# Moving the feed-forward down-weight block sums from VectorE to accumulating GpSimd DMAs

A Trainium2 kernel in raw Bass, reviewed for correctness before it was run.

## The reference

~~~python
import math
import jax, jax.numpy as jnp
from jax import lax
import numpy as np
D_MODEL = 1024
BATCH = 1
SEQ = 512
DEPTH = 2
N_EVEN = (DEPTH + 1) // 2
N_ODD = DEPTH // 2
RMS_EPS = 1e-6
D_FF = 2816
MAX_POS_OFFSET = 1024
GLA_HEADS = 4
GLA_DK = 128
GLA_DV = 256
GLA_QK = GLA_HEADS * GLA_DK
GLA_V = GLA_HEADS * GLA_DV
GLA_GATE_RANK = 16
GLA_GATE_NORMALIZER = 16.0
GLA_CHUNK = 64
SSM_HEADS = 16
SSM_HEADDIM = 64
SSM_DINNER = SSM_HEADS * SSM_HEADDIM
SSM_GROUPS = 4
SSM_DSTATE = 128
SSM_CONV = 4
SSM_CHUNK = 64
SSM_CONV_DIM = SSM_DINNER + 2 * SSM_GROUPS * SSM_DSTATE
AB_SPLITS = (GLA_QK, GLA_QK, GLA_V, GLA_V, GLA_GATE_RANK, SSM_DINNER, SSM_CONV_DIM, SSM_HEADS)
AB_IN = sum(AB_SPLITS)
AB_CAT = GLA_V + SSM_DINNER
MLA_HEADS = 8
MLA_Q_RANK = 384
MLA_KV_RANK = 256
MLA_NOPE = 128
MLA_ROPE = 64
MLA_V = 128
MLA_QK = MLA_NOPE + MLA_ROPE
MLA_DOWN = MLA_Q_RANK + MLA_KV_RANK + MLA_ROPE
ROPE_THETA = 10000.0
ATTN_BLOCK = 128
kernel_name = "hybrid_gla_ssd_mla_macaron"
def rmsnorm(x, w):
    xf = x.astype(jnp.float32)
    y = xf * lax.rsqrt(jnp.mean(xf * xf, axis=-1, keepdims=True) + RMS_EPS)
    return (y * w.astype(jnp.float32)).astype(x.dtype)
def swiglu(h, w_gate, w_up, w_down):
    return (jax.nn.silu(h @ w_gate) * (h @ w_up)) @ w_down
def gla_chunked(q, k, v, log_a):
    b_, t, h, dk = q.shape
    dv = v.shape[-1]
    nc = t // GLA_CHUNK
    f32 = jnp.float32
    def chunks(u):
        return u.astype(f32).reshape(b_, nc, GLA_CHUNK, h, u.shape[-1]).transpose(1, 0, 3, 2, 4)
    qc, kc, vc = chunks(q), chunks(k), chunks(v)
    bc = jnp.cumsum(chunks(log_a), axis=-2)
    causal = jnp.tril(jnp.ones((GLA_CHUNK, GLA_CHUNK), dtype=bool))[:, :, None]
    def step(state, inp):
        qi, ki, vi, bi = inp
        b_last = bi[:, :, -1:, :]
        o_inter = jnp.einsum('bhik,bhkv->bhiv', qi * jnp.exp(bi), state)
        decay = jnp.exp(jnp.where(causal, bi[:, :, :, None, :] - bi[:, :, None, :, :], -jnp.inf))
        scores = jnp.einsum('bhik,bhijk->bhij', qi, decay * ki[:, :, None, :, :])
        o = o_inter + jnp.einsum('bhij,bhjv->bhiv', scores, vi)
        k_dec = ki * jnp.exp(b_last - bi)
        state = state * jnp.exp(b_last)[:, :, 0, :, None] + jnp.einsum('bhjk,bhjv->bhkv', k_dec, vi)
        return state, o
    s0 = jnp.zeros((b_, h, dk, dv), f32)
    _, out = lax.scan(step, s0, (qc, kc, vc, bc))
    return out.transpose(1, 0, 3, 2, 4).reshape(b_, t, h, dv).astype(v.dtype)
def segsum(a):
    n = a.shape[-1]
    cs = jnp.cumsum(a, axis=-1)
    mask = jnp.tril(jnp.ones((n, n), dtype=bool))
    return jnp.where(mask, cs[..., :, None] - cs[..., None, :], -jnp.inf)
def ssd_chunked(x, a, bm, cm):
    b_, t, h, p = x.shape
    g, n = bm.shape[-2:]
    r = h // g
    c = t // SSM_CHUNK
    l = SSM_CHUNK
    x = x.reshape(b_, c, l, g, r, p)
    a = a.reshape(b_, c, l, g, r).transpose(0, 3, 4, 1, 2)
    bm = bm.reshape(b_, c, l, g, n)
    cm = cm.reshape(b_, c, l, g, n)
    a_cum = jnp.cumsum(a, axis=-1)
    decay_in = jnp.exp(segsum(a))
    cb = jnp.einsum('bclgn,bcsgn->bgcls', cm, bm)
    y_diag = jnp.einsum('bgrcls,bcsgrp->bclgrp', cb[:, :, None] * decay_in, x)
    decay_states = jnp.exp(a_cum[..., -1:] - a_cum).transpose(0, 3, 4, 1, 2)
    states = jnp.einsum('bcsgn,bcsgrp->bcgrpn', bm, x * decay_states[..., None])
    states = jnp.concatenate([jnp.zeros_like(states[:, :1]), states], axis=1)
    chunk_decay = jnp.exp(segsum(jnp.pad(a_cum[..., -1], ((0, 0), (0, 0), (0, 0), (1, 0)))))
    states = jnp.einsum('bgrzc,bcgrpn->bzgrpn', chunk_decay, states)[:, :-1]
    y_off = jnp.einsum('bclgn,bcgrpn->bclgrp', cm, states) * jnp.exp(a_cum).transpose(0, 3, 4, 1, 2)[..., None]
    return (y_diag + y_off).reshape(b_, t, h, p)
def causal_depthwise_conv(u, w, bias):
    ch = u.shape[-1]
    out = lax.conv_general_dilated(u, w[:, None, :].astype(u.dtype), window_strides=(1,),
                                   padding=[(SSM_CONV - 1, 0)], dimension_numbers=('NWC', 'WIO', 'NWC'),
                                   feature_group_count=ch)
    return out + bias.astype(u.dtype)
def gla_ssd_mixer(h, w_in, gla_w_gate2, gla_b_gate2, gla_norm_w, conv_w, conv_b, dt_bias, a_log,
                  d_skip, ssm_norm_w, w_out):
    f32 = jnp.float32
    b_, t, _ = h.shape
    points, acc = [], 0
    for s in AB_SPLITS[:-1]:
        acc += s
        points.append(acc)
    q, k, v, g, a_low, z, xbc, dt = jnp.split(h @ w_in, points, axis=-1)
    q = q.reshape(b_, t, GLA_HEADS, GLA_DK) * (GLA_DK ** -0.5)
    k = k.reshape(b_, t, GLA_HEADS, GLA_DK)
    v = v.reshape(b_, t, GLA_HEADS, GLA_DV)
    log_a = jax.nn.log_sigmoid((a_low @ gla_w_gate2 + gla_b_gate2).astype(f32)) / GLA_GATE_NORMALIZER
    o = gla_chunked(q, k, v, log_a.reshape(b_, t, GLA_HEADS, GLA_DK))
    o = rmsnorm(o, gla_norm_w) * jax.nn.silu(g.reshape(b_, t, GLA_HEADS, GLA_DV))
    o_gla = o.reshape(b_, t, GLA_V)
    xbc = jax.nn.silu(causal_depthwise_conv(xbc, conv_w, conv_b))
    xs, bm, cm = jnp.split(xbc, [SSM_DINNER, SSM_DINNER + SSM_GROUPS * SSM_DSTATE], axis=-1)
    dt = jax.nn.softplus(dt.astype(f32) + dt_bias.astype(f32))
    a = -jnp.exp(a_log.astype(f32))
    xs = xs.reshape(b_, t, SSM_HEADS, SSM_HEADDIM).astype(f32)
    y = ssd_chunked(xs * dt[..., None], dt * a,
                    bm.reshape(b_, t, SSM_GROUPS, SSM_DSTATE).astype(f32),
                    cm.reshape(b_, t, SSM_GROUPS, SSM_DSTATE).astype(f32))
    y = y + d_skip.astype(f32)[:, None] * xs
    y = y.reshape(b_, t, SSM_DINNER) * jax.nn.silu(z.astype(f32))
    gs = SSM_DINNER // SSM_GROUPS
    y = rmsnorm(y.reshape(b_, t, SSM_GROUPS, gs), ssm_norm_w.reshape(SSM_GROUPS, gs))
    y = y.reshape(b_, t, SSM_DINNER).astype(h.dtype)
    return jnp.concatenate([o_gla, y], axis=-1) @ w_out
def apply_rope(u, cos, sin):
    u1, u2 = jnp.split(u, 2, axis=-1)
    return jnp.concatenate([u1 * cos - u2 * sin, u2 * cos + u1 * sin], axis=-1).astype(u.dtype)
def mla_mixer(h, positions, w_down, q_norm_w, w_uq, kv_norm_w, w_ukv, w_o):
    f32 = jnp.float32
    b_, t, _ = h.shape
    cq, ckv, k_rope = jnp.split(h @ w_down, [MLA_Q_RANK, MLA_Q_RANK + MLA_KV_RANK], axis=-1)
    q = (rmsnorm(cq, q_norm_w) @ w_uq).reshape(b_, t, MLA_HEADS, MLA_QK)
    q_nope, q_rope = q[..., :MLA_NOPE], q[..., MLA_NOPE:]
    kv = (rmsnorm(ckv, kv_norm_w) @ w_ukv).reshape(b_, t, MLA_HEADS, MLA_NOPE + MLA_V)
    k_nope, v = kv[..., :MLA_NOPE], kv[..., MLA_NOPE:]
    inv_freq = ROPE_THETA ** (-jnp.arange(0, MLA_ROPE, 2, dtype=f32) / MLA_ROPE)
    ang = positions.astype(f32)[..., None] * inv_freq
    cos, sin = jnp.cos(ang), jnp.sin(ang)
    q_rope = apply_rope(q_rope, cos[:, :, None, :], sin[:, :, None, :])
    k_rope = apply_rope(k_rope, cos, sin)
    scale = MLA_QK ** -0.5
    outs = []
    for start in range(0, t, ATTN_BLOCK):
        end = start + ATTN_BLOCK
        s = (jnp.einsum('bqhd,bkhd->bhqk', q_nope[:, start:end], k_nope[:, :end])
             + jnp.einsum('bqhd,bkd->bhqk', q_rope[:, start:end], k_rope[:, :end])).astype(f32) * scale
        mask = (start + jnp.arange(ATTN_BLOCK))[:, None] >= jnp.arange(end)[None, :]
        p = jax.nn.softmax(jnp.where(mask, s, -jnp.inf), axis=-1).astype(v.dtype)
        outs.append(jnp.einsum('bhqk,bkhd->bqhd', p, v[:, :end]))
    o = jnp.concatenate(outs, axis=1).reshape(b_, t, MLA_HEADS * MLA_V)
    return o @ w_o
def setup_inputs(seed: int = 0) -> dict:
    key = jax.random.key(seed)
    keys = list(jax.random.split(key, 64))
    f32 = jnp.float32
    def nk():
        return keys.pop()
    def w(shape, fan_in):
        return jax.random.normal(nk(), shape, f32) * (fan_in ** -0.5)
    def gain(shape):
        return 1.0 + 0.05 * jax.random.normal(nk(), shape, f32)
    def bias(shape, s=0.02):
        return s * jax.random.normal(nk(), shape, f32)
    d, fdim = D_MODEL, D_FF
    x = jax.random.normal(nk(), (BATCH, SEQ, D_MODEL), f32)
    positions = (jax.random.randint(nk(), (BATCH, 1), 0, MAX_POS_OFFSET, dtype=jnp.int32)
                 + jnp.arange(SEQ, dtype=jnp.int32)[None, :])
    dt0 = jnp.exp(jax.random.uniform(nk(), (N_EVEN, SSM_HEADS), f32, math.log(1e-3), math.log(1e-1)))
    dt_bias = dt0 + jnp.log(-jnp.expm1(-dt0))
    a_log = jnp.log(jax.random.uniform(nk(), (N_EVEN, SSM_HEADS), f32, 1.0, 16.0))
    return {
        "x": x,
        "positions": positions,
        "ffn1_pre_norm": gain((DEPTH, d)),
        "ffn1_w_gate": w((DEPTH, d, fdim), d),
        "ffn1_w_up": w((DEPTH, d, fdim), d),
        "ffn1_w_down": w((DEPTH, fdim, d), fdim),
        "ffn1_post_norm": gain((DEPTH, d)),
        "mix_pre_norm": gain((DEPTH, d)),
        "mix_post_norm": gain((DEPTH, d)),
        "ffn2_pre_norm": gain((DEPTH, d)),
        "ffn2_w_gate": w((DEPTH, d, fdim), d),
        "ffn2_w_up": w((DEPTH, d, fdim), d),
        "ffn2_w_down": w((DEPTH, fdim, d), fdim),
        "ffn2_post_norm": gain((DEPTH, d)),
        "ab_w_in": w((N_EVEN, d, AB_IN), d),
        "gla_w_gate2": w((N_EVEN, GLA_GATE_RANK, GLA_QK), GLA_GATE_RANK),
        "gla_b_gate2": bias((N_EVEN, GLA_QK), 0.1),
        "gla_norm": gain((N_EVEN, GLA_DV)),
        "ssm_conv_w": w((N_EVEN, SSM_CONV, SSM_CONV_DIM), SSM_CONV),
        "ssm_conv_b": bias((N_EVEN, SSM_CONV_DIM)),
        "ssm_dt_bias": dt_bias,
        "ssm_a_log": a_log,
        "ssm_d": 1.0 + 0.1 * jax.random.normal(nk(), (N_EVEN, SSM_HEADS), f32),
        "ssm_norm": gain((N_EVEN, SSM_DINNER)),
        "ab_w_out": w((N_EVEN, AB_CAT, d), AB_CAT),
        "mla_w_down": w((N_ODD, d, MLA_DOWN), d),
        "mla_q_norm": gain((N_ODD, MLA_Q_RANK)),
        "mla_w_uq": w((N_ODD, MLA_Q_RANK, MLA_HEADS * MLA_QK), MLA_Q_RANK),
        "mla_kv_norm": gain((N_ODD, MLA_KV_RANK)),
        "mla_w_ukv": w((N_ODD, MLA_KV_RANK, MLA_HEADS * (MLA_NOPE + MLA_V)), MLA_KV_RANK),
        "mla_w_o": w((N_ODD, MLA_HEADS * MLA_V, d), MLA_HEADS * MLA_V),
    }
def reference(x, positions, ffn1_pre_norm, ffn1_w_gate, ffn1_w_up, ffn1_w_down, ffn1_post_norm,
              mix_pre_norm, mix_post_norm, ffn2_pre_norm, ffn2_w_gate, ffn2_w_up, ffn2_w_down,
              ffn2_post_norm, ab_w_in, gla_w_gate2, gla_b_gate2, gla_norm, ssm_conv_w, ssm_conv_b,
              ssm_dt_bias, ssm_a_log, ssm_d, ssm_norm, ab_w_out, mla_w_down, mla_q_norm, mla_w_uq,
              mla_kv_norm, mla_w_ukv, mla_w_o):
    for i in range(DEPTH):
        f = swiglu(rmsnorm(x, ffn1_pre_norm[i]), ffn1_w_gate[i], ffn1_w_up[i], ffn1_w_down[i])
        x = x + 0.5 * rmsnorm(f, ffn1_post_norm[i])
        h = rmsnorm(x, mix_pre_norm[i])
        j = i // 2
        if i % 2 == 0:
            m = gla_ssd_mixer(h, ab_w_in[j], gla_w_gate2[j], gla_b_gate2[j], gla_norm[j], ssm_conv_w[j],
                              ssm_conv_b[j], ssm_dt_bias[j], ssm_a_log[j], ssm_d[j], ssm_norm[j], ab_w_out[j])
        else:
            m = mla_mixer(h, positions, mla_w_down[j], mla_q_norm[j], mla_w_uq[j], mla_kv_norm[j],
                          mla_w_ukv[j], mla_w_o[j])
        x = x + rmsnorm(m, mix_post_norm[i])
        f = swiglu(rmsnorm(x, ffn2_pre_norm[i]), ffn2_w_gate[i], ffn2_w_up[i], ffn2_w_down[i])
        x = x + 0.5 * rmsnorm(f, ffn2_post_norm[i])
    return x
_drawn_inputs = setup_inputs
def setup_inputs(seed=0):
    import zlib
    import numpy as np
    out = dict(_drawn_inputs(seed))
    spreads = {}
    factors = {'gla_b_gate2': 3.225, 'gla_norm': 2.99, 'mla_q_norm': 2.867, 'ssm_conv_b': 3.346}
    for name, (base, spread) in spreads.items():
        noise = np.random.default_rng([zlib.crc32(name.encode()), seed]).standard_normal(out[name].shape)
        drawn = base * np.exp(spread * noise) if base else spread * noise
        out[name] = __import__('jax').numpy.asarray(drawn.astype(out[name].dtype))
    for name, factor in factors.items():
        out[name] = (out[name] * factor).astype(out[name].dtype)
    return out
~~~

## The kernel before

This version passed the check below.

Parts that the change does not touch are left out, as marked.

~~~python
from contextlib import ExitStack
import numpy as np
import concourse.bass as bass
from concourse import mybir
F32 = mybir.dt.float32
F32R = mybir.dt.float32r
I32 = mybir.dt.int32
U8 = mybir.dt.uint8
ALU = mybir.AluOpType
ACT = mybir.ActivationFunctionType
AX_X = mybir.AxisListType.X
ds = bass.ds
P = 128
T = 512
NC = T // P
D = 1024
DK = D // P
F = 2816
FT = F // P
EPS = 1e-6
N_FFN = 4
N_SUB = 6
EVEN, ODD = 1, 4
GH, GDV = 4, 256
RANK = 16
SPANS = (64, 32, 16, 8, 4, 2, 1)
SH, SV, SG = 16, 64, 4
A_LOW, A_LOW_AGAIN, DT_ROWS = 64, 96, 64
AHEAD = 7
MH, QR, KR, ROPE = 8, 3, 2, 64
RAW = 4
RING, INNER = 6, 4
TAIL = 4
FFN_OF = {0: 0, 2: 1, 3: 2, 5: 3}
FIRST = ("gate_up0", "qk_small", "gate_up1", "gate_up2", "latent", "gate_up3")
LAST = ("down0", "even_out", "down1", "down2", "odd_out", "down3")
SCORE_SCALE = (P + ROPE) ** -0.5
PAIRS = FT // 2
GROUPS = (PAIRS + 1) // 2
HALF_T = T // 2
# ... lines 41 to 45 left out
DOWN = plan_down()
DOWN_AT = {item: n for n, item in enumerate(DOWN)}
WEIGHT_ROW = {"M1": 0, "M3": 2, "M2": 3}
SUM_ROW = {"M5": 0, "M7": 1, "M6": 2, "M4": 3}
UNIT = {"M1": 0, "M5": 1, "M6": 2, "M4": 0, "M2": 1, "M7": 2, "M3": 3}
BANK = {"M1": 6, "M2": 6, "M6": 2, "M7": 2, "M4": 2, "M5": 4, "M3": 4}
PHASE_A = 3 * GROUPS
E1_AFTER, V_AFTER, U2_AFTER = [DOWN_AT[name, GROUPS - 1] for name in ("M1", "M5", "M6")]
C22_AFTER, C12_AFTER, C21_AFTER = [DOWN_AT[name, GROUPS - 1] for name in ("M7", "M3", "M4")]
REFINED_AFTER = [3 + 17 * j // 10 for j in range(PAIRS)]
JOB_PAIRS = (6, 2)
RELOAD_AFTER = [max(0, REFINED_AFTER[j] - 5) for j in range(PAIRS)]
ROUND = 1.5 * 2 ** 23
TURN_1 = 6.28125
TURN_2 = float(np.float32(round((2 * np.pi - TURN_1) * 2 ** 20) / 2 ** 20))
TURN = (TURN_1, TURN_2, 2 * np.pi - TURN_1 - TURN_2)
PI_BELOW = float(np.nextafter(np.float32(np.pi), np.float32(0)))
# ... lines 63 to 121 left out
def build_trunk(nc, dram, sums, spilled, out):
# ... lines 123 to 129 left out
    with ExitStack() as ctx:
        def sb(name, shape, dt=F32):
            return ctx.enter_context(nc.sbuf_tensor(name, shape, dt))
        def sem(name):
            return ctx.enter_context(nc.semaphore(name))
        def parts(*shapes):
            with ExitStack() as inner:
                return [inner.enter_context(nc.sbuf_tensor(name, [P, rows, width], dt)) for name, rows, width, dt in shapes]
# ... lines 138 to 159 left out
        AROWS = 2 * FT
# ... lines 161 to 188 left out
        def squares_before(b, what, c):
            if b == 0:
                return 2 * c + 2
            if b - 1 in FFN_OF:
                order = ["E0", "E1", "F0", "F1", "X0", "X1", "E2", "E3", "F2", "X2", "F3", "X3"]
                if b == N_SUB:
# ... lines 195 to 200 left out
            return 8 + 16 * (b - 1) + NC + sum(2 if name[0] == "X" else 1 for name in at)
        chunks_before = [sum(1 if r in FFN_OF else NC - 1 for r in range(s)) for s in range(N_SUB)]
        def pair(j):
            return rows(a_split, 4 * j, 4)
        spare_rows = a_rows.rearrange("p (j r) t -> p j r t", r=4)
        silu_rows = [rows(a_rows, 4 * b + 3) for b in range(2)]
        job_rows = [spare_rows[:, JOB_PAIRS[b]:JOB_PAIRS[b] + 4, 3, :] for b in range(2)]
        first_raw, second_raw = rows(extra, 0, 2), rows(extra, 2, 2)
        back = [rows(normed, 2 * q, 2) for q in range(4)]
# ... lines 210 to 214 left out
        V_ROWS, G_ROWS, Q, K, LOG_A, SMALL = 0, 8, 16, 20, 24, 28
        CAT_HEAD, CAT_GROUP = (30, 34, 0, 8), (4, 12, None, 20)
        Z_ROWS = (28, 29, 42, 43)
# ... lines 218 to 225 left out
        HALF_P = P // 2
        MASKS = len(SPANS) * HALF_P + P
# ... lines 228 to 257 left out
        SPARE_ROWS = (12, 12, 28, 16)
# ... lines 259 to 265 left out
        QN, QROPE, KN, VT, KROPE_RAW = 0, 8, 12, 20, 27
        LATENT_BLOCK = (QR, QR + 1, None, 0, 1, 2)
# ... lines 268 to 275 left out
        SCORE_GROUPS = (((3, 0, 0),), ((2, 0, 1), (0, 3 * P, 2)), ((1, 0, 3),))
        PROBS_AT = {3: 0, 2: T, 0: T + 3 * P, 1: 2 * T}
        SCORE_BANKS = ((2, 3, 4), (5, 6, 7))
# ... lines 279 to 285 left out
        ps = ctx.enter_context(nc.psum_tensor("ps", [P, 8, T], F32))
# ... lines 287 to 293 left out
        x_in = [sem(f"x_in{c}") for c in range(NC)]
        consts_made, gain_row_in, gain_spread = sem("consts_made"), sem("gain_row_in"), sem("gain_spread")
        raw_in = [sem(f"raw_in{r}") for r in range(RAW)]
        hi_done, lo_done = sem("hi_done"), sem("lo_done")
        slot_done, chunk_done = sem("slot_done"), sem("chunk_done")
        square_done = sem("square_done")
        update0_done, update1_done = sem("update0_done"), sem("update1_done")
        meanf_ready, rf_ready = sem("meanf_ready"), sem("rf_ready")
        x_ready = sem("x_ready")
        meanx_ready, rx_ready = sem("meanx_ready"), sem("rx_ready")
        normed_ready, turned = sem("normed_ready"), sem("turned")
        h_hi_ready, h_lo_ready = sem("h_hi_ready"), sem("h_lo_ready")
        sums_ready, mean_ready, rstd_col_ready = sem("sums_ready"), sem("mean_ready"), sem("rstd_col_ready")
        diag_ready, spread_ready, rstd_ready = sem("diag_ready"), sem("spread_ready"), sem("rstd_ready")
        silu_done = sem("silu_done")
        a_ready = sem("a_ready")
        first_sums, second_sums = sem("first_sums"), sem("second_sums")
        first_hi, first_lo, second_hi, second_lo = sem("first_hi"), sem("first_lo"), sem("second_hi"), sem("second_lo")
        spill_out = sem("spill_out")
        back_in = [sem(f"back_in{q}") for q in range(4)]
        job_in, job_out = [sem(f"job_in{b}") for b in range(2)], [sem(f"job_out{b}") for b in range(2)]
        weight_sums = sem("weight_sums")
        e1_done, v_done, u2_done = sem("e1_done"), sem("v_done"), sem("u2_done")
        c22_done, u3_done, c12_done = sem("c22_done"), sem("u3_done"), sem("c12_done")
        c21_done, c11_done = sem("c21_done"), sem("c11_done")
        def uses(f, j, ring):
            return f * len(range(j % ring, PAIRS, ring)) + j // ring
        dve_step, act_step, stored = sem("dve_step"), sem("act_step"), sem("stored")
        tile_taken, small_taken, vg_taken, z_taken = sem("tile_taken"), sem("small_taken"), sem("vg_taken"), sem("z_taken")
        tokens_done = sem("tokens_done")
        conv_started, conv_step, conv_done = sem("conv_started"), sem("conv_step"), sem("conv_done")
        x_silu, bc_silu = sem("x_silu"), sem("bc_silu")
        decay_logits, logit_ready, softplus_ready = sem("decay_logits"), sem("logit_ready"), sem("softplus_ready")
        log_a_ready = sem("log_a_ready")
        gla_diff, gla_decay, gla_factors = sem("gla_diff"), sem("gla_decay"), sem("gla_factors")
        gla_products, gla_merged, states_ready = sem("gla_products"), sem("gla_merged"), sem("states_ready")
        keys_turned, keys_taken = sem("keys_turned"), sem("keys_taken")
        gla_out, head_squares, head_gated, head_turned = sem("gla_out"), sem("head_squares"), sem("head_gated"), sem("head_turned")
        dt_signal, dt_act, dt_cum, dt_far = sem("dt_signal"), sem("dt_act"), sem("dt_cum"), sem("dt_far")
        cols_turned, cols_ready, sources_ready = sem("cols_turned"), sem("cols_ready"), sem("sources_ready")
        x_turned, x_taken, x_far_ready, skip_ready = sem("x_turned"), sem("x_taken"), sem("x_far_ready"), sem("skip_ready")
        cb_ready, cb_taken, cb_far_taken = sem("cb_ready"), sem("cb_taken"), sem("cb_far_taken")
        head_row_ready, diff_ready, diff_taken = sem("head_row_ready"), sem("diff_ready"), sem("diff_taken")
# ... lines 337 to 362 left out
        FAR = [(0, 1), (1, 2), (2, 3), (0, 2), (1, 3), (0, 3)]
        even_at, tile_end, gates_end = plan_even()
        stream = stages["vg"][0]
        DECAY_BANKS = (4, 5, 5, 4)
        INNER_END = last_slot[EVEN] + 6
        @block.sync
        def _(sp):
# ... lines 370 to 373 left out
            def load_pair(n, f, name, m):
                if name in SUM_ROW:
                    for j in range(2 * m, min(2 * m + 2, PAIRS)):
                        sp.wait_ge(job_out[j % 2], 16 * (uses(f, j, 2) + 1))
                source, row = (sums[f], SUM_ROW[name]) if name in SUM_ROW else (dram[f"w_down{f}"], WEIGHT_ROW[name])
                count = min(2, PAIRS - 2 * m)
                sp.wait_ge(lo_done, n - RAW + 1)
                sp.dma_start(raw[n % RAW][:, 0:count * T].rearrange("p (j t) -> p j t", t=T),
                             source[2 * m:2 * m + count, :, row, :].rearrange("j p t -> p j t")).then_inc(raw_in[n % RAW], 16)
            def load_x(c):
                sp.dma_start(x[:, c, :], dram["x"][c * P:c * P + P, :]).then_inc(x_in[c], 16)
            def load_gain_pre(s):
                sp.wait_ge(normed_ready, 8 * s)
                if s == EVEN + 1:
                    sp.wait_ge(group_turned, 2 * SG)
                sp.dma_start(gain_pre[:, :], dram["gains"][s:s + 1, :].to_broadcast([P, D])).then_inc(gain_pre_in, 16)
            def load_gain_post(s):
                if s:
                    sp.wait_ge(update1_done, NC * s)
                if s == EVEN:
                    sp.wait_ge(group_turned, 2 * SG)
                sp.dma_start(gain_post[:, :], dram["gains"][N_SUB + s:N_SUB + s + 1, :].to_broadcast([P, D])).then_inc(gain_post_in, 16)
            load_x(0)
            load_x(1)
            load(0, dram["w_gate_up0"][0])
            load(1, dram["w_gate_up0"][1])
            load_x(2)
            load(2, dram["w_gate_up0"][2])
            load_x(3)
            load(3, dram["w_gate_up0"][3])
            for s in range(N_SUB):
                names = [n for n in stages if first_slot[s] <= stages[n][0] < first_slot[s + 1]]
                for name in names:
                    first, slots = stages[name]
                    for n in range(RAW if first == 0 else 0, slots):
                        if name.startswith("down"):
                            load_pair(first + n, FFN_OF[s], *DOWN[n])
                        else:
                            load(first + n, dram["w_" + name][n])
                        if first + n == (last_slot[s] + 11 if s == EVEN else first_slot[s] + 8) and s + 1 < N_SUB:
                            load_gain_pre(s + 1)
                        if first + n == {EVEN: last_slot[s] + 11, ODD: last_slot[s]}.get(s, first_slot[s] + 7):
                            load_gain_post(s)
            for c in range(NC):
                for half in range(2):
                    sp.wait_ge(x_ready, 8 * (N_SUB - 1) + 2 * c + half + 1)
                    sp.dma_start(out[c * P:c * P + P, half * T:half * T + T], x[:, c, half * T:half * T + T]).then_inc(stored, 16)
            sp.wait_ge(stored, 16 * 2 * NC)
        @block.gpsimd
        def _(pool):
            nc.gpsimd.memset(ones[:, :], 1.0).then_inc(consts_made, 1)
            nc.gpsimd.memset(minus_half[:, :], -0.5).then_inc(consts_made, 1)
            pool.wait_ge(consts_made, 2)
            def split_low(n):
                pool.wait_ge(lo_done, n)
                pool.wait_ge(hi_done, n + 1)
                nc.gpsimd.tensor_tensor(w_lo[buffer_of[n]][:, :], raw[n % RAW][:, :],
                                        w_hi[buffer_of[n]][:, :].bitcast(F32), ALU.subtract).then_inc(lo_done, 1)
            def split_some(name, start, stop):
                for n in range(start, stop):
                    split_low(stages[name][0] + n)
            def power(n, to):
                pool.wait_ge(mean_ready, n + 1)
                nc.gpsimd.tensor_tensor(to, mean[:, :], minus_half[:, :], ALU.pow).then_inc(rstd_col_ready, 1)
            def root_f(b, c):
                pool.wait_ge(meanf_ready, NC * (b - 1) + c + 1)
                nc.gpsimd.tensor_tensor(stat(RF, b, c), stat(MEANF, b, c), minus_half[:, 0:1], ALU.pow).then_inc(rf_ready, 1)
            def root_x(b, c):
                pool.wait_ge(meanx_ready, NC * b + c + 1)
                nc.gpsimd.tensor_tensor(stat(RX, b, c), stat(MEANX, b, c), minus_half[:, 0:1], ALU.pow).then_inc(rx_ready, 1)
            for b in range(N_SUB + 1):
                if b - 1 in FFN_OF:
                    root_f(b, 0)
                    root_f(b, 1)
                    if b < N_SUB:
                        root_x(b, 0)
                        root_x(b, 1)
                for c in range(2 if b - 1 in FFN_OF else 0, NC):
                    if b:
                        root_f(b, c)
                    if b < N_SUB:
                        root_x(b, c)
                if b == EVEN:
                    for n in range(GH + SG):
                        power(n, rstd_col[:, :])
                if b == ODD:
                    split_some("latent", INNER, 6)
                    split_some("up", 0, 1)
                    power(norms["kv_latent"], rstd_col[:, :])
                    split_some("up", 1, 5)
                    power(norms["q_latent"], rstd_q)
                    split_some("up", 5, 9)
                    split_some("odd_out", 0, INNER)
        @block.scalar
        def _(act):
            steps = [0]
            def after(ins):
                steps[0] += 1
                ins.then_inc(act_step, 1)
                act.wait_ge(act_step, steps[0])
            def copy(to, source, scale=1.0):
                return nc.scalar.activation(to, source, ACT.Copy, scale=scale)
            def split_high(n):
                act.wait_ge(raw_in[n % RAW], 16 * (n // RAW + 1))
                if slot_before[n] is not None:
                    act.wait_ge(slot_done, slot_before[n] + 1)
                copy(w_hi[buffer_of[n]][:, :], raw[n % RAW][:, :]).then_inc(hi_done, 1)
            def load_job(f, j):
                if uses(f, j, 2):
                    act.wait_ge(job_out[j % 2], 16 * uses(f, j, 2))
                act.dma_start(job_rows[j % 2], dram[f"w_down{f}"][j]).then_inc(job_in[j % 2], 16)
            def store_job(f, j):
                act.wait_ge(weight_sums, PAIRS * f + j + 1)
                act.dma_start(sums[f][j], job_rows[j % 2]).then_inc(job_out[j % 2], 16)
            def spill(f, j):
                act.wait_ge(second_sums, PAIRS * f + j + 1)
                act.dma_start(spilled[f][j], second_raw).then_inc(spill_out, 16)
            def reload(f, j):
                act.wait_ge(spill_out, 16 * (PAIRS * f + j + 1))
                if j >= 4:
                    act.wait_ge(second_lo, PAIRS * f + j - 3)
                act.dma_start(back[j % 4], spilled[f][j]).then_inc(back_in[j % 4], 16)
            squares = [0]
            def mean_square(source, to):
                n = squares[0]
                squares[0] += 1
                if n >= 2:
                    act.wait_ge(square_done, n - 1)
                to_junk = four(junk[n % 2][:, :]) if len(source.shape) == 3 else junk[n % 2][:, :]
                nc.scalar.activation(to_junk, source, ACT.Square, scale=1.0 / 32.0, accum_out=to).then_inc(square_done, 1)
            def square0(b, c):
                if b - 1 in FFN_OF:
                    f = FFN_OF[b - 1]
                    act.wait_ge(c22_done if c < 2 else c12_done, 2 * f + c % 2 + 1)
                    mean_square(chunk(update, c, 1), stat(SSF0, b, c))
# ... lines 509 to 516 left out
            def square1(b, c):
                if b - 1 in FFN_OF:
                    act.wait_ge(c21_done if c < 2 else c11_done, 2 * FFN_OF[b - 1] + c % 2 + 1)
                    mean_square(late_sum[c], stat(SSF1, b, c))
                    return
# ... lines 522 to 534 left out
            def boundary(b):
                first = first_slot[b]
                if b == 0:
# ... lines 538 to 551 left out
                    return
                if b - 1 in FFN_OF:
                    square0(b, 2)
                    square0(b, 3)
# ... lines 556 to 592 left out
            def odd_inputs():
                act.dma_start(angle[0].bitcast(I32), dram["positions"].to_broadcast([P, T])).then_inc(odd_in, 16)
                act.dma_start(causal, dram["causal"]).then_inc(odd_in, 16)
                act.dma_start(turn_mat, dram["turn"]).then_inc(odd_in, 16)
            def out_stage(s, n, done=0):
                for j in range(done, max(2 * half_slots[s] - TAIL, half_slots[s] + 1)):
# ... lines 599 to 606 left out
            def ffn(f, s):
                first = first_slot[s]
                for tile in range(FT):
# ... lines 610 to 616 left out
                    if odd_tile:
# ... lines 618 to 621 left out
                        if j + 1 < PAIRS:
                            load_job(f, j + 1)
                    elif j == 0:
                        load_job(f, 0)
                    else:
# ... lines 627 to 631 left out
            def down_stage(f, s, n):
                at = last_slot[s]
                act.wait_ge(slot_done, at)
                for k in range(C12_AFTER + 1):
# ... lines 636 to 643 left out
                    for j in range(PAIRS):
                        if k == REFINED_AFTER[j]:
                            act.wait_ge(back_in[j % 4], 16 * (uses(f, j, 4) + 1))
                            act.wait_ge(first_lo, PAIRS * f + PAIRS)
                            act.wait_ge(slot_done, at + max(DOWN_AT[name, j // 2] for name in ("M1", "M5", "M6")) + 1)
# ... lines 649 to 865 left out
            def odd():
# ... lines 867 to 957 left out
                out_stage(ODD, last_slot[ODD] + INNER)
            act.dma_start(gain_row, dram["gains"][0:1, :]).then_inc(gain_row_in, 16)
            act.dma_start(ident[:, :], dram["ident"]).then_inc(consts_in, 16)
            for s in range(N_SUB):
                boundary(s)
                if s == 0:
                    act.dma_start(mixer_cols[:, 0:144], dram["mixer_cols"]).then_inc(cols_in, 16)
                if s == EVEN:
                    act.wait_ge(cols_in, 16)
                    act.wait_ge(update1_done, NC)
                    act.dma_start(masks_in, dram["level_mask"]).then_inc(even_in, 16)
                    act.dma_start(tri, dram["tri"]).then_inc(even_in, 16)
                    act.dma_start(gate2[A_LOW:A_LOW_AGAIN + RANK, :], dram["gate2"]).then_inc(even_in, 16)
                    even()
                elif s == ODD:
                    odd()
                else:
                    ffn(FFN_OF[s], s)
            boundary(N_SUB)
        @block.tensor
        def _(pe):
            def products(bank, n, column, hi, lo, first, last, at=0):
                b = buffer_of[n]
                w_h, w_l = w_hi[b][:, column:column + P], w_lo[b][:, column:column + P]
                to = ps[:, bank, at:at + hi.shape[-1]]
                nc.tensor.matmul(to, w_h, hi, start=first, stop=False)
                nc.tensor.matmul(to, w_h, lo, start=False, stop=False)
                return nc.tensor.matmul(to, w_l, hi, start=False, stop=last)
            def token_products(bank, n, part, hi, lo, first, last):
                b = buffer_of[n]
                w_h, w_l = w_hi[b][:, part * T:part * T + T], w_lo[b][:, part * T:part * T + T]
                nc.tensor.matmul(ps[:, bank, :], hi, w_h, start=first, stop=False)
                nc.tensor.matmul(ps[:, bank, :], hi, w_l, start=False, stop=False)
                return nc.tensor.matmul(ps[:, bank, :], lo, w_h, start=False, stop=last)
            def slot_ready(n):
                pe.wait_ge(lo_done, n + 1)
# ... lines 994 to 1005 left out
            def opening():
                pe.wait_ge(h_hi_ready, 4)
                for m in range(2):
                    pe.wait_ge(hi_done, m + 1)
                    for k in range(DK):
                        nc.tensor.matmul(ps[:, 4 + m, 0:256], w_hi[buffer_of[m]][:, k * P:k * P + P], h_hi[:, k, 0:256], start=k == 0, stop=False)
                pe.wait_ge(h_lo_ready, 4)
                for m in range(2):
                    for k in range(DK):
                        nc.tensor.matmul(ps[:, 4 + m, 0:256], w_hi[buffer_of[m]][:, k * P:k * P + P], h_lo[:, k, 0:256], start=False, stop=False)
                    slot_ready(m)
                    for k in range(DK):
                        nc.tensor.matmul(ps[:, 4 + m, 0:256], w_lo[buffer_of[m]][:, k * P:k * P + P], h_hi[:, k, 0:256], start=False, stop=k == DK - 1)
            def first_four(s):
                first = first_slot[s]
# ... lines 1021 to 1151 left out
            def even():
# ... lines 1153 to 1179 left out
                def gates(g):
                    first = stream + gates_end[g] // 8 - 2
                    for n in range(2):
                        slot_ready(first + n)
                        b = buffer_of[first + n]
                        for c in range(NC):
# ... lines 1186 to 1188 left out
                            for part in range(4):
# ... lines 1190 to 1193 left out
                                if c == NC - 1 and part == 3:
                                    last.then_inc(slot_done, 1)
                                elif block == DK - 1:
                                    last.then_inc(tokens_done, 1)
                                if part % 2:
                                    yield
                def projections():
# ... lines 1201 to 1207 left out
                    for g in range(SG):
                        for m in range(4):
                            n = 4 * g + m
                            if g == 0:
                                pe.wait_ge(vg_taken, 12 + n + 1)
                            elif m < 2:
                                pe.wait_ge(conv_done, n - 1)
                            else:
# ... lines 1216 to 1248 left out
                def head(h):
# ... lines 1250 to 1289 left out
                    for ic in range(NC):
                        nc.tensor.matmul(ps[:, 6 + ic // 2, (ic % 2) * GDV:(ic % 2) * GDV + GDV], scores[:, ic, :], v_of(h, ic),
                                         start=ic % 2 == 0, stop=False)
                    pe.wait_ge(states_ready, 2 * h + 2)
                    for ic in range(1, NC):
                        last = nc.tensor.matmul(ps[:, 6 + ic // 2, (ic % 2) * GDV:(ic % 2) * GDV + GDV],
                                                rows(a_rows, LOG_A + h)[:, ic * P:ic * P + P], gla_states[ic - 1], start=False, stop=ic != 2)
                    last.then_inc(gla_out, 1)
                def group(g):
# ... lines 1299 to 1314 left out
                    def near(r):
                        project_to(even_at["near", g, r])
                        pe.wait_ge(decay_ready, 4 * g + r + 1)
                        for c in range(NC):
                            to = ps[:, 6 + c // 2, (c % 2) * 256 + r * SV:(c % 2) * 256 + r * SV + SV]
                            last = nc.tensor.matmul(to, decay[g][r][:, c * P:c * P + P], x_dt[:, c, r * SV:r * SV + SV], start=False,
                                                    stop=r == 3 and c % 2 == 1)
                        last.then_inc(near_done, 1)
# ... lines 1323 to 1351 left out
                    for c in range(NC):
                        for m in range(2):
                            at = (c % 2) * 256 + m * P
                            nc.tensor.matmul(ps[:, 6 + c // 2, at:at + P], x_rows[m][:, c * P:c * P + P], skip[m], start=(c % 2, m) == (0, 0), stop=False)
                    near(0)
                    near(1)
# ... lines 1358 to 1385 left out
            def odd():
# ... lines 1387 to 1431 left out
                def scores_of(n):
# ... lines 1433 to 1447 left out
                    for qt in (3, 2, 0, 1):
                        bank, at = bank_at[qt]
                        if qt == 1 and n >= 2:
                            pe.wait_ge(o_lo_ready, n - 1)
                        nc.tensor.matmul(ps[:, bank, at:at + (qt + 1) * P], q[:, qt * P:qt * P + P], k[:, 0:(qt + 1) * P], start=at == 0, stop=False)
                    pe.wait_ge(rope_swap, 32 * (i + 1))
                    for qt, source, part in ((3, q_low, low), (2, q_high, high), (0, q_high, high), (1, q_low, low)):
                        bank, at = bank_at[qt]
                        last = nc.tensor.matmul(ps[:, bank, at:at + (qt + 1) * P], source[part, qt * P:qt * P + P], krope[part, 0:(qt + 1) * P],
                                                start=False, stop=qt != 2)
                        if qt != 2:
                            last.then_inc(scores_done, 1)
# ... lines 1460 to 1530 left out
            for s in range(N_SUB):
                if s == EVEN:
                    even()
                elif s == ODD:
                    odd()
                else:
                    ffn(FFN_OF[s], s)
        @block.vector
        def _(dve):
            steps = [0]
            def signal(ins):
                steps[0] += 1
                ins.then_inc(dve_step, 1)
            def settle():
                dve.wait_ge(dve_step, steps[0])
            def after(ins):
                signal(ins)
                settle()
            def tt(to, a, b, op):
# ... lines 1550 to 1558 left out
            def update0(b, c):
                dve.wait_ge(gain_post_in, 16 * b)
                if b - 1 in FFN_OF:
                    dve.wait_ge(square_done, squares_before(b, "E", c))
                    stt(chunk(update, c, 1), chunk(update, c, 1), -0.5, four(gain_post[:, T:D]), ALU.mult, ALU.mult).then_inc(update0_done, 1)
# ... lines 1564 to 1567 left out
            def scale_late(b, c):
                dve.wait_ge(c21_done if c < 2 else c11_done, 2 * FFN_OF[b - 1] + c % 2 + 1)
                dve.wait_ge(gain_post_in, 16 * b)
                stt(chunk(update, c, 0), four(late_sum[c]), 0.5, four(gain_post[:, 0:T]), ALU.mult, ALU.mult).then_inc(update1_done, 1)
# ... lines 1572 to 1612 left out
            def boundary(b):
                first = first_slot[b]
                if b == 0:
# ... lines 1616 to 1640 left out
                    return
                if b - 1 in FFN_OF:
                    update0(b, 2)
                    update0(b, 3)
# ... lines 1645 to 1711 left out
            def ffn(f, s):
                first = first_slot[s]
                for tile in range(FT):
# ... lines 1715 to 1718 left out
                    if not odd_tile and PAIRS * f + j:
                        dve.wait_ge(first_lo, PAIRS * f + j)
                    if odd_tile and PAIRS * f + j:
                        dve.wait_ge(spill_out, 16 * (PAIRS * f + j))
                    tt(raw_pair[:, 0:2 * HALF_T], silu_rows[odd_tile], ps[:, (5 + 2 * tile) % 8, :], ALU.mult).then_inc(a_ready, 1)
                    split_low(first + 2 * tile + RING)
                    if odd_tile:
                        dve.wait_ge(a_ready, FT * f + tile + 1)
                        a21, a11, s1, s2 = [first_raw[:, n * HALF_T:(n + 1) * HALF_T] for n in range(4)]
                        a22, a12, s3, s4 = [second_raw[:, n * HALF_T:(n + 1) * HALF_T] for n in range(4)]
                        signal(tt(s1, a22, a21, ALU.subtract))
                        signal(tt(s3, a11, a21, ALU.subtract))
                    split_low(first + 2 * tile + 1 + RING)
                    if odd_tile:
                        settle()
                        stt(s2, s1, -1.0, a11, ALU.mult, ALU.subtract).then_inc(first_sums, 1)
                        dve.wait_ge(first_sums, PAIRS * f + j + 1)
                        stt(s4, a12, -1.0, s2, ALU.mult, ALU.subtract).then_inc(second_sums, 1)
                        dve.wait_ge(first_hi, PAIRS * f + j + 1)
                        tt(pair(j)[:, 3 * HALF_T:6 * HALF_T], first_raw[:, HALF_T:4 * HALF_T], pair(j)[:, 0:3 * HALF_T].bitcast(F32),
                           ALU.subtract).then_inc(first_lo, 1)
                        if j == 0:
                            sum_weights(f, 0)
                    elif tile:
                        sum_weights(f, j)
                down_stage(f, s, last_slot[s] + RING)
            def sum_weights(f, j):
                b11, b12, b22, b21 = [job_rows[j % 2][:, n, :] for n in range(4)]
                dve.wait_ge(job_in[j % 2], 16 * (uses(f, j, 2) + 1))
                signal(tt(b11, b11, b12, ALU.add))
                after(tt(b12, b12, b22, ALU.add))
                after(tt(b22, b11, b22, ALU.add))
                tt(b21, b22, b21, ALU.add).then_inc(weight_sums, 1)
            def down_stage(f, s, n):
                at = last_slot[s]
                def add_bank(to, source, name, c, done):
                    tt(to, source, four(ps[:, BANK[name] + c, :]), ALU.add).then_inc(done, 1)
                for k in range(C12_AFTER + 1):
                    if k == U2_AFTER:
                        dve.wait_ge(slot_done, at + U2_AFTER + 1)
                        for c in range(2):
                            dve.wait_ge(e1_done, 2 * f + c + 1)
                            add_bank(chunk(update, c, 0), chunk(update, 2 + c, 0), "M6", c, u2_done)
                    if k == V_AFTER:
                        dve.wait_ge(slot_done, at + V_AFTER + 1)
                        for c in range(2):
                            dve.wait_ge(u2_done, 2 * f + c + 1)
                            add_bank(chunk(update, 2 + c, 1), chunk(update, c, 0), "M5", c, v_done)
                    if k == C22_AFTER:
                        dve.wait_ge(slot_done, at + C22_AFTER + 1)
                        for c in range(2):
                            dve.wait_ge(v_done, 2 * f + c + 1)
                            add_bank(chunk(update, c, 1), chunk(update, 2 + c, 1), "M7", c, c22_done)
                            add_bank(chunk(update, c, 0), chunk(update, c, 0), "M7", c, u3_done)
# ... lines 1773 to 1811 left out
            def even():
# ... lines 1813 to 1874 left out
                def head(h):
# ... lines 1876 to 1960 left out
                    if h == 0:
                        log_decay(1)
                        step_sizes()
                    elif h == 1:
                        log_decay(3)
                    states()
# ... lines 1967 to 2176 left out
            for s in range(N_SUB):
                boundary(s)
                if s == EVEN:
                    dve.wait_ge(cols_in, 16)
                    even()
                elif s == ODD:
                    odd()
                else:
                    ffn(FFN_OF[s], s)
            boundary(N_SUB)
def blocks_of(w):
# ... lines 2188 to 2198 left out
def constants():
# ... lines 2200 to 2209 left out
    }, np.tile(frequencies, 4)
def lay_out(a):
# ... lines 2212 to 2216 left out
    for f in range(N_FFN):
# ... lines 2218 to 2220 left out
        down = a[ffn + "_w_down"][layer].reshape(PAIRS, 2, P, 2, T)
        arrays[f"w_down{f}"] = np.stack([down[:, 0, :, 0], down[:, 0, :, 1], down[:, 1, :, 1], down[:, 1, :, 0]], axis=2)
    w_in = a["ab_w_in"][0]
    sizes = (GH * P, GH * P, GH * GDV, GH * GDV, RANK, SH * SV, SH * SV + 2 * SG * P, SH)
# ... lines 2225 to 2248 left out
    for kind, i, m, block, _ in plan_odd()[0]:
        if kind == "k":
            up[block:block + KR] = ukv[:, 2 * i + m, :P].reshape(KR, P, P)
        elif kind == "q":
            w = np.concatenate([uq[:, 2 * i, P:], uq[:, 2 * i + 1, P:]], axis=1) if m == 0 else uq[:, 2 * i + m - 1, :P]
            up[block:block + QR] = w.reshape(QR, P, P)
        elif m == 0:
            up[block:block + KR * NC] = ukv[:, 4 * i:4 * i + 4, P:].reshape(KR, P, 4, P).transpose(0, 2, 1, 3).reshape(KR * NC, P, P)
    arrays["w_up"] = up.reshape(9, 8, P, P).transpose(0, 2, 1, 3).reshape(9, P, D)
# ... lines 2258 to 2261 left out
    cols[:, 80:84] = columns_of(a["gla_b_gate2"][0])
    cols[:, 84:86] = columns_of(a["gla_norm"][0])
    cols[:, 86:94] = np.repeat(a["ssm_d"][0], SV).reshape(8, P).T
    cols[:, 94:102] = columns_of(a["ssm_norm"][0])
    cols[0:DT_ROWS, 102] = np.tile(a["ssm_dt_bias"][0], DT_ROWS // SH)
    cols[0:DT_ROWS, 103] = np.tile(a["ssm_a_log"][0], DT_ROWS // SH)
    for n in range(DT_ROWS // (2 * SH)):
        ones_rows, cum_rows = slice(2 * n * SH, (2 * n + 1) * SH), slice((2 * n + 1) * SH, (2 * n + 2) * SH)
        cols[ones_rows, 110:126] = np.eye(SH)
        cols[cum_rows, 126:142] = np.eye(SH)
        cols[ones_rows, 142] = -1.0
        cols[cum_rows, 143] = 1.0
    cols[:, 104:107] = columns_of(a["mla_q_norm"][0])
    cols[:, 107:109] = columns_of(a["mla_kv_norm"][0])
    cols[:, 109] = frequencies
    arrays["mixer_cols"] = cols
    return {k: np.ascontiguousarray(v) for k, v in arrays.items()}
def kernel(**inputs):
    import concourse.bacc as bacc
    from concourse.bass_utils import run_bass_kernel_spmd
    arrays = lay_out({k: np.asarray(v) for k, v in inputs.items()})
    nc = bacc.Bacc("TRN2", target_bir_lowering=False, num_devices=1, dynamic_dma_scratch_size=1024)
    dram = {k: nc.dram_tensor("in_" + k, v.shape, mybir.dt.from_np(v.dtype), kind="ExternalInput").ap() for k, v in arrays.items()}
    out = nc.dram_tensor("out_x", (T, D), F32, kind="ExternalOutput").ap()
    sums = [nc.dram_tensor(f"sums{f}", (PAIRS, P, 4, T), F32, kind="Internal").ap() for f in range(N_FFN)]
    spilled = [nc.dram_tensor(f"spilled{f}", (PAIRS, P, 2 * T), F32, kind="Internal").ap() for f in range(N_FFN)]
    build_trunk(nc, dram, sums, spilled, out)
    result = run_bass_kernel_spmd(nc, [{"in_" + k: v for k, v in arrays.items()}], core_ids=[0])
    return result.results[0]["out_x"][None]
~~~

## The change

The sums of down-projection weight blocks that the seven-product scheme needs were four VectorE adds per pair of tiles. The change takes them off VectorE and has the GpSimd queue form them in place with DMAs that use `accum_op=ALU.add`. The first two take the untouched blocks from DRAM, so they are independent and can run together; the other two follow in a chain. Completion semaphores replace the VectorE step counter, and the DMA scratch grows to make room for the descriptors.

~~~diff
--- before.py
+++ after.py
@@ -311,9 +311,10 @@
         first_hi, first_lo, second_hi, second_lo = sem("first_hi"), sem("first_lo"), sem("second_hi"), sem("second_lo")
         spill_out = sem("spill_out")
         back_in = [sem(f"back_in{q}") for q in range(4)]
         job_in, job_out = [sem(f"job_in{b}") for b in range(2)], [sem(f"job_out{b}") for b in range(2)]
-        weight_sums = sem("weight_sums")
+        weight_sums = [sem(f"weight_sums{b}") for b in range(2)]
+        outer_sums, middle_sum = sem("outer_sums"), sem("middle_sum")
         e1_done, v_done, u2_done = sem("e1_done"), sem("v_done"), sem("u2_done")
         c22_done, u3_done, c12_done = sem("c22_done"), sem("u3_done"), sem("c12_done")
         c21_done, c11_done = sem("c21_done"), sem("c11_done")
         def uses(f, j, ring):
@@ -431,8 +432,18 @@
                                         w_hi[buffer_of[n]][:, :].bitcast(F32), ALU.subtract).then_inc(lo_done, 1)
             def split_some(name, start, stop):
                 for n in range(start, stop):
                     split_low(stages[name][0] + n)
+            def sum_weights(f, j):
+                b11, b12, b22, b21 = [job_rows[j % 2][:, n, :] for n in range(4)]
+                source = dram[f"w_down{f}"][j]
+                pool.wait_ge(job_in[j % 2], 16 * (uses(f, j, 2) + 1))
+                nc.gpsimd.dma_start(b11, source[:, 1, :], accum_op=ALU.add).then_inc(outer_sums, 16)
+                nc.gpsimd.dma_start(b12, source[:, 2, :], accum_op=ALU.add).then_inc(outer_sums, 16)
+                pool.wait_ge(outer_sums, 32 * (PAIRS * f + j + 1))
+                nc.gpsimd.dma_start(b22, b11, accum_op=ALU.add).then_inc(middle_sum, 16)
+                pool.wait_ge(middle_sum, 16 * (PAIRS * f + j + 1))
+                nc.gpsimd.dma_start(b21, b22, accum_op=ALU.add).then_inc(weight_sums[j % 2], 16)
             def power(n, to):
                 pool.wait_ge(mean_ready, n + 1)
                 nc.gpsimd.tensor_tensor(to, mean[:, :], minus_half[:, :], ALU.pow).then_inc(rstd_col_ready, 1)
             def root_f(b, c):
@@ -452,8 +463,11 @@
                     if b:
                         root_f(b, c)
                     if b < N_SUB:
                         root_x(b, c)
+                if b in FFN_OF:
+                    for j in range(PAIRS):
+                        sum_weights(FFN_OF[b], j)
                 if b == EVEN:
                     for n in range(GH + SG):
                         power(n, rstd_col[:, :])
                 if b == ODD:
@@ -482,9 +496,9 @@
                 if uses(f, j, 2):
                     act.wait_ge(job_out[j % 2], 16 * uses(f, j, 2))
                 act.dma_start(job_rows[j % 2], dram[f"w_down{f}"][j]).then_inc(job_in[j % 2], 16)
             def store_job(f, j):
-                act.wait_ge(weight_sums, PAIRS * f + j + 1)
+                act.wait_ge(weight_sums[j % 2], 16 * (uses(f, j, 2) + 1))
                 act.dma_start(sums[f][j], job_rows[j % 2]).then_inc(job_out[j % 2], 16)
             def spill(f, j):
                 act.wait_ge(second_sums, PAIRS * f + j + 1)
                 act.dma_start(spilled[f][j], second_raw).then_inc(spill_out, 16)
@@ -1736,20 +1750,9 @@
                         stt(s4, a12, -1.0, s2, ALU.mult, ALU.subtract).then_inc(second_sums, 1)
                         dve.wait_ge(first_hi, PAIRS * f + j + 1)
                         tt(pair(j)[:, 3 * HALF_T:6 * HALF_T], first_raw[:, HALF_T:4 * HALF_T], pair(j)[:, 0:3 * HALF_T].bitcast(F32),
                            ALU.subtract).then_inc(first_lo, 1)
-                        if j == 0:
-                            sum_weights(f, 0)
-                    elif tile:
-                        sum_weights(f, j)
                 down_stage(f, s, last_slot[s] + RING)
-            def sum_weights(f, j):
-                b11, b12, b22, b21 = [job_rows[j % 2][:, n, :] for n in range(4)]
-                dve.wait_ge(job_in[j % 2], 16 * (uses(f, j, 2) + 1))
-                signal(tt(b11, b11, b12, ALU.add))
-                after(tt(b12, b12, b22, ALU.add))
-                after(tt(b22, b11, b22, ALU.add))
-                tt(b21, b22, b21, ALU.add).then_inc(weight_sums, 1)
             def down_stage(f, s, n):
                 at = last_slot[s]
                 def add_bank(to, source, name, c, done):
                     tt(to, source, four(ps[:, BANK[name] + c, :]), ALU.add).then_inc(done, 1)
@@ -2279,9 +2282,9 @@
 def kernel(**inputs):
     import concourse.bacc as bacc
     from concourse.bass_utils import run_bass_kernel_spmd
     arrays = lay_out({k: np.asarray(v) for k, v in inputs.items()})
-    nc = bacc.Bacc("TRN2", target_bir_lowering=False, num_devices=1, dynamic_dma_scratch_size=1024)
+    nc = bacc.Bacc("TRN2", target_bir_lowering=False, num_devices=1, dynamic_dma_scratch_size=4096)
     dram = {k: nc.dram_tensor("in_" + k, v.shape, mybir.dt.from_np(v.dtype), kind="ExternalInput").ap() for k, v in arrays.items()}
     out = nc.dram_tensor("out_x", (T, D), F32, kind="ExternalOutput").ap()
     sums = [nc.dram_tensor(f"sums{f}", (PAIRS, P, 4, T), F32, kind="Internal").ap() for f in range(N_FFN)]
     spilled = [nc.dram_tensor(f"spilled{f}", (PAIRS, P, 2 * T), F32, kind="Internal").ap() for f in range(N_FFN)]
~~~

## The check

The check is the build for the chip, then a run in the instruction-level simulator with its race detector on. The run must end, and the outputs must be finite and agree with the reference within bounds. The ways it can end:

A. it passes
B. a data race: two accesses to the same memory (SBUF, PSUM or DRAM) that nothing orders, a PSUM bank conflict among them
C. a semaphore race: a wait that different increments can meet, or an increment or clear that is not ordered with a wait and can change what the wait sees
D. deadlock or hang: instructions wait on each other for ever, whether the build finds the cycle, the simulator stops, or the run times out
E. NaN or inf turns up in an output or on the way
F. wrong values: finite, but they differ from the reference by more than the check allows
G. a read of memory that was never written or still holds another tile's data, or an access out of bounds
H. the build refuses the kernel: no space, an operand or instruction that the hardware rules do not allow, or a check of the builder such as low-precision accumulation
I. the chip stops the program with an error

## The review, before the run

**Algebra.** The old code computed b11+b12, b12+b22, (b11+b12)+b22 and then that plus b21, in place. The new first pair adds `source[:, 1, :]` and `source[:, 2, :]`. `lay_out` stacks rows as b11, b12, b22, b21, so these are the original b12 and b22. The next DMA adds the new b11 into b22, and the last adds the new b22 into b21. These are the same fp32 sums, with the same operands in each.

**Order inside a job.**
- The first pair writes different rows, and each reads its source from an input tensor, so neither touches the other's bytes.
- `pool.wait_ge(outer_sums, 32 * (PAIRS * f + j + 1))` demands both increments of 16. No third DMA on that semaphore can be in flight, because the next job's pair follows this wait.
- `middle_sum` has one DMA in flight and is waited in every trip.
- The Trainium skill's page "DMA: Bandwidth & Descriptors" requires a completion wait between dependent accumulates, even on one queue. Both dependent steps have one.

**Load and store.**
- Pool waits `job_in[j % 2]` for `16 * (uses(f, j, 2) + 1)` before touching the rows.
- Pool does not wait for the last DMA of a job. That is why `weight_sums` is now a pair of semaphores by parity: jobs 0 and 1 of a layer can overlap, while j and j+2 cannot.
- Load j+2 waits `job_out` of j, which follows the store of j, which waits `weight_sums[j % 2]`.
- With PAIRS = 11, `uses` counts six jobs per layer for even j and five for odd j, so the values rise by 16 without gaps.
- The store reads all four rows. The last DMA was issued after both earlier waits, so its semaphore covers every row.

**Deadlock.**
- Pool needs only `job_in` and its own DMAs once the boundary roots are done.
- Those roots are needed before a complete normalised input exists, hence before the first silu. ScalarE's stores come after that.
- The loop reaches `sum_weights` for b = 0, 2, 3 and 5, the four keys of `FFN_OF`.
- The next boundary's `root_f` needs M7, which reads `sums`, so finishing the jobs first adds no cycle.

**Removed VectorE code.**
- The `after` calls in the old `sum_weights` incremented `dve_step`, but the counter lives in Python and drops with them.
- s1 and s3 still meet their own `settle()`. s2 and s4 use `first_sums` and `second_sums`. No remaining hazard leaned on the removed waits.

**Reuse of the rows.**
- Job rows are row 3 of pairs 2–5 and 6–9. In the gate-up loop `pair(j)` uses three rows of its four, and silu uses pairs 0 and 1.
- Later mixers are ordered after the stores through `job_out`, the Sync queue's load, `raw_in` and the weight splits.

**Types and engine.** ScalarE loads these rows from F32 DRAM without a cast, so they are F32. Accumulation is issued from GpSimd, the only queue that the same skill page allows for it. Each DMA covers 128 partitions of 2 KiB, with at most a few in flight.

**Semaphores.** Three more are created. The visible ones number a little over a hundred, below the 256 on the core, of which some are reserved.

**Least trusted place.** `dynamic_dma_scratch_size=4096` takes 3072 more bytes of every partition.
- The Trainium skill's page "SBUF — State Buffer" gives 224 KiB active, 229376 bytes. That leaves 225280 for tensors, down from 228352.
- A rough count is 88 KiB for the activations, 48 for split weights, 32 for h, 16 each for raw and x, and 8 each for gains and `extra`. That is 216 KiB, or 221184 bytes, assuming `update` and `normed` alias h.
- This leaves 4096 bytes for `ident`, `mixer_cols`, statistics and any separate `junk`. Two F32 junk tiles of 2 KiB would use all of it.
- The allocation lines are omitted, so this stays open. The size looks chosen for the descriptors, and aliasing through `parts` may cover `junk`.

No ordering or counting fault survives. Space is the main remaining risk.

Chances: A 0.62, B 0.05, C 0.03, D 0.03, E 0.01, F 0.03, G 0.01, H 0.21, I 0.01.

Forecast: A

## The result

The version passed the check. It also gave the right result on a Trainium2 chip.

## Why

The check passed and the chip gave the right result. What follows is why the riskiest places hold. Every slip named below is not run.

**The chain within a job.** The sums feed one another:
- b11 and b12 first;
- then b22 from b11;
- then b21 from b22.

The Trainium skill's DMA page says that one queue does not order a DMA that reads what an earlier one wrote. An accumulate also reads its destination. Two waits supply the order: `pool.wait_ge(outer_sums, 32 * (PAIRS * f + j + 1))` and `pool.wait_ge(middle_sum, 16 * (PAIRS * f + j + 1))`. Without either, the next DMA could add a half-written row.

**The first pair.** These two DMAs may run together because their sources are `source[:, 1, :]` and `source[:, 2, :]` in DRAM. Had the first read b12 from the job rows, it would have read what the second writes. They share `outer_sums`, but the wait asks for both full increments, and the next pair is issued only after it. Waiting for 16 per job would have let engine completions of the two DMAs mix.

**The value of the sums.** `lay_out` stacks b11, b12, b22, b21, so rows 1 and 2 of `source` are the original b12 and b22. By the time b22 is updated, b11 holds b11+b12. b21 then takes the finished b22. These are the operands of the removed VectorE adds.

**The overlap of jobs.** Pool does not wait for the last DMA of a job, so those of jobs 0 and 1 of a layer can both be in flight. `weight_sums` is therefore one semaphore per parity. The store waits `16 * (uses(f, j, 2) + 1)`. With PAIRS = 11, even j gives six uses per layer and odd j five, so each target is one step of 16 above the last.

Job j+2 cannot add to the same semaphore early:
- its Pool work waits for its load;
- its load waits `job_out` of j;
- the store of j comes after the `weight_sums` wait of j.

**The DRAM load before the sums.** Pool waits `job_in[j % 2]` for `16 * (uses(f, j, 2) + 1)` before it touches the rows.

**No cycle.** In Pool's code the boundary roots come first, then eleven `sum_weights`, then the roots of the next boundary. In ScalarE's code `boundary(s)` comes before `ffn`, which holds the loads; the lines that call `store_job` are omitted. Pool in `sum_weights` waits only for ScalarE's loads and for its own DMAs. The next boundary's `root_f` waits on `meanf_ready`, whose increment is among the omitted lines but should follow the squares; `square0` for chunks 0 and 1 waits on `c22_done`, which follows M7, and the M7 loads wait `job_out`. Finishing the sums first is thus the required order.

**The removed VectorE waits.** `after` raised `steps[0]` and `dve_step` together, so both fall away together. s1 and s3 still meet `settle()`, and s2 meets its wait on `first_sums`.

**Space.** The scratch grew from 1024 to 4096. The build accepted it, which settles that the tensors fit. The margin cannot be worked out, because the allocation lines are omitted and no printed line gives the unit of the parameter.

Not settled: whether the change is faster, whether 1024 would still have sufficed, and where exactly `store_job` is called, since that line is omitted.

## On a chip

The Trainium skill's DMA page says that an accumulating DMA can lose a write landing between its read and its write, and its SBUF page says that VectorE in a 2-port mode can starve GpSimd's descriptor generation; a simulator pass alone proves neither the rounding of the in-flight add nor this timing. Here the chip also gave the right result, which supports the ordering and the sums, but no timing is shown.

## The review in hindsight

The forecast was right. The deciding step was "The Trainium skill's page "DMA: Bandwidth & Descriptors" requires a completion wait between dependent accumulates, even on one queue. Both dependent steps have one." With the parity argument for `weight_sums` and the counts of six and five, it closed the race and the semaphore suspicions from the printed lines.

One real weakness is the space estimate. "takes 3072 more bytes of every partition" treats `dynamic_dma_scratch_size` as bytes per partition, and no printed line says so. The remaining 4096 bytes then rest on a list of tensors whose allocations are omitted. The review said this stays open, and its 0.21 for H reflected that; the build found room.

## What to carry to other kernels

When adds move from an engine to accumulating DMAs, list for each DMA what it reads, its destination included, and put a full completion wait before any DMA that depends on another. Where two DMAs are meant to run together, check that neither reads or writes bytes that the other writes; taking sources from an untouched copy helps, but the destinations must differ too. Give each DMA that may be in flight its own semaphore, or wait for the sum of all increments before issuing more, and recompute every wait in steps of 16 across all trips.
